# A change to a kernel

A Trainium2 kernel in Tile. Each change is traced through the code before it is run; then its result is given, and at the end why.

## The inputs

From the reference program:

~~~python
D_MODEL = 1024
BATCH = 1
SEQ = 2048
DEPTH = 1
DEC_BATCH = 8
DEC_SEQ = 8
PAST_LEN = 16384
PAGE_SIZE = 128
MIX_WIDTH = D_MODEL
RET_HEADS = 4
RET_DK = (MIX_WIDTH // 2) // RET_HEADS
RET_DV = RET_DK
RET_W = RET_HEADS * RET_DK
HG_HEADS = 4
HG_DK = (MIX_WIDTH - RET_W) // HG_HEADS
HG_DV = HG_DK
HG_W = HG_HEADS * HG_DK
IN_COLS = 4 * RET_W + 4 * HG_W
D_FF = 4 * D_MODEL
CHUNK = 64
ROPE_BASE = 10000.0
NORM_EPS = 1e-6
kernel_name = "retnet_hgrn2_parallel_heads_step"
_drawn_inputs = setup_inputs
def setup_inputs(seed: int = 0) -> dict:
    key = jax.random.key(seed)
    ks = jax.random.split(key, 16)
    f32 = jnp.float32
    nrm = lambda k, shape, s: jax.random.normal(k, shape, f32) * s
    return {
        "x_prompt": nrm(ks[0], (BATCH, SEQ, D_MODEL), 1.0),
        "x_sample": nrm(ks[1], (DEC_BATCH, DEC_SEQ, D_MODEL), 1.0),
        "state_ret": nrm(ks[2], (DEPTH, DEC_BATCH, RET_HEADS, RET_DK, RET_DV), 0.3),
        "state_hgrn": nrm(ks[3], (DEPTH, DEC_BATCH, HG_HEADS, HG_DK, HG_DV), 0.3),
        "norm_mix_w": 1.0 + nrm(ks[4], (DEPTH, D_MODEL), 0.02),
        "w_in": nrm(ks[5], (DEPTH, D_MODEL, IN_COLS), D_MODEL ** -0.5),
        "ret_norm_w": 1.0 + nrm(ks[6], (DEPTH, RET_DV), 0.02),
        "hgrn_norm_w": 1.0 + nrm(ks[7], (DEPTH, HG_DV), 0.02),
        "lb_logits": nrm(ks[8], (DEPTH + 1, HG_W), 0.5),
        "w_out": nrm(ks[9], (DEPTH, MIX_WIDTH, D_MODEL), MIX_WIDTH ** -0.5),
        "norm_ffn_w": 1.0 + nrm(ks[10], (DEPTH, D_MODEL), 0.02),
        "w_up": nrm(ks[11], (DEPTH, D_MODEL, D_FF), D_MODEL ** -0.5),
        "w_down": nrm(ks[12], (DEPTH, D_FF, D_MODEL), D_FF ** -0.5),
        "final_norm_w": 1.0 + nrm(ks[13], (D_MODEL,), 0.02),
    }
def setup_inputs(seed=0):
    import zlib
    import numpy as np
    out = dict(_drawn_inputs(seed))
    spreads = {}
    factors = {'ret_norm_w': 6.779, 'hgrn_norm_w': 6.822, 'norm_ffn_w': 3.486, 'final_norm_w': 2.737}
    for name, (base, spread) in spreads.items():
        noise = np.random.default_rng([zlib.crc32(name.encode()), seed]).standard_normal(out[name].shape)
        drawn = base * np.exp(spread * noise) if base else spread * noise
        out[name] = __import__('jax').numpy.asarray(drawn.astype(out[name].dtype))
    for name, factor in factors.items():
        out[name] = (out[name] * factor).astype(out[name].dtype)
    return out
~~~

## The kernel

This version passes the check below. Parts that the changes do not touch are left out, as marked.

~~~python
from collections import deque
from contextlib import ExitStack
import numpy as np
import concourse.bass as bass
from concourse import mybir
F32 = mybir.dt.float32
F32R = mybir.dt.float32r
U8 = mybir.dt.uint8
AF = mybir.ActivationFunctionType
ALU = mybir.AluOpType
P = 128
D = 1024
KB = D // P
# ... lines 14 to 16 left out
NS = NSEQ * SLEN
PAST = 16384
H = 4
DK = 128
FF = 4096
# ... lines 22 to 28 stand in the diff
GROUPS = ((NS, 0, 640), (0, 640, 640), (0, 1280, 768))
NT = NS + SEQ
WT = 1024
N_IN, N_OUT, N_UP, N_DN = 32, 8, 32, 32
W_OUT0 = N_IN
W_UP0 = W_OUT0 + N_OUT
W_DN0 = W_UP0 + N_UP
NW = W_DN0 + N_DN
C_ID = 0
C_RM = C_ID + P
C_RS = C_RM + H * P
C_GQ = C_RS + H * P
C_GS = C_GQ + H * P
C_KS = C_GS + H * NS
C_KSS = C_KS + H
C_SM = C_KSS + H
NCONST = C_SM + NSEQ
V_MIX, V_FFN, V_FIN, V_RN, V_HN, V_LB = 0, 8, 16, 24, 25, 26
NVEC = V_LB + 2 * H
def constants():
# ... lines 49 to 53 left out
    same = (s // SLEN == t // SLEN) & (s < NS) & (t < NS)
    for h, g in enumerate(GAM):
        dec = np.where(s <= t, g ** np.maximum(t - s, 0), 0.0) * sc
        c[:, C_RM + h * P:C_RM + (h + 1) * P] = dec
        c[:, C_RS + h * P:C_RS + (h + 1) * P] = np.where(same, dec, 0.0)
# ... lines 59 to 74 left out
    cs = np.zeros((P, 2, NT), np.float32)
# ... lines 76 to 85 left out
def lay_out_weights(w_in, w_out, w_up, w_down):
# ... lines 87 to 89 left out
    for part, p in in_blocks():
# ... lines 91 to 98 left out
    wo = w_out.reshape(2, H, P, KB, P)
    for ps in (range(0, H - 1), range(H - 1, H)):
        bl = [wo[kind, p, :, n] for n in range(KB) for p in ps for kind in (1, 0)]
# ... lines 102 to 104 left out
    wu = w_up.reshape(KB, P, FF // P, P)
# ... lines 106 to 114 left out
class Kernel:
    def __init__(self, tc, I, O):
        self.tc, self.nc, self.I, self.O = tc, tc.nc, I, O
        self.sides = deque()
    def tick(self):
        while self.sides:
            try:
                next(self.sides[0])
                return
            except StopIteration:
                self.sides.popleft()
    def flush(self):
        while self.sides:
            for _ in self.sides.popleft():
# ... lines 129 to 143 stand in the diff
            self.wts[j] = (hi, lo)
            self.w_next += 1
        return self.wts[i]
    def next_weight(self):
        i = self.w_use
        self.w_use += 1
        r = self.weight(i)
        self.wts.pop(i - 4, None)
        return r
    def take(self, n):
        out = []
        for _ in range(n):
            if not self.blocks:
                hi, lo = self.next_weight()
# ... lines 158 to 179 stand in the diff
    def rsqrt(self, out, src, scratch, eps):
        self.nc.scalar.activation(scratch, src, AF.Ln, bias=eps)
        self.nc.scalar.activation(out, scratch, AF.Exp, scale=-0.5)
    def sigmoid(self, out, src):
        self.nc.scalar.activation(out, src, AF.Sigmoid)
        with self.tc.high_priority():
            self.tc.keep_in_program_order(self.nc.scalar.preload_act_table_set("natural_log_exp_and_others"))
    def mm(self, cols=512):
        return self.pm.tile([P, 512], F32, tag="mm", name="mm")[:, :cols]
    def build(self):
        nc, tc, I = self.nc, self.tc, self.I
        with ExitStack() as ctx:
# ... lines 192 to 197 stand in the diff
            self.w_next = self.w_use = 0
# ... lines 199 to 210 stand in the diff
            self.ones_d = cp.tile([P, P], F32, name="ones_d")
            self.ones_h = cp.tile([P, P], F32, name="ones_h")
            nc.vector.memset(self.ones_d, 1.0 / D)
            nc.vector.memset(self.ones_h, 1.0 / DK)
            eps = cp.tile([P, 2], F32, name="eps")
            nc.vector.memset(eps[:, 0:1], EPS)
            nc.vector.memset(eps[:, 1:2], EPS * DK)
            self.eps, self.eps_h = eps[:, 0:1], eps[:, 1:2]
            self.con, self.vec, self.msk = con, vec, msk
            self.ident = con[:, C_ID:C_ID + P]
            gs = []
            off = 0
            for ns, p0, n in GROUPS:
                g = type("G", (), {})()
                g.ns, g.p0, g.n, g.T, g.off = ns, p0, n, ns + n, off
                off += g.T
                nch = n // C
                first = nch // 2
# ... lines 229 to 239 stand in the diff
            nc.gpsimd.memset(self.reset, 1.0)
            nc.gpsimd.memset(self.reset[:, P:].rearrange("p (c t) -> p c t", t=SLEN)[:, :, 0:1], 0.0)
            self.S = cp.tile([P, 2 * H, P], F32, name="S")
            self.AT = [cp.tile([P, 3, P], F32, name=f"AT{i}") for i in range(2)]
            for a in self.AT:
# ... lines 245 to 248 left out
            for i, g in enumerate(gs):
                if i:
                    self.sides.append(self.finish(gs[i - 1]))
                self.mix(g)
                self.out_proj(g)
# ... lines 254 to 261 stand in the diff
        t = cp.tile([P, 6, H], F32, name="lbt")
        self.lb = cp.tile([P, H], F32, name="lb")
        self.a1 = cp.tile([P, H], F32, name="a1")
        self.na1 = cp.tile([P, H], F32, name="na1")
        mx, e0, e1, sm = t[:, 0], t[:, 1], t[:, 2], t[:, 3]
        nc.vector.tensor_tensor(out=mx, in0=l0, in1=l1, op=ALU.max)
        nc.vector.tensor_tensor(out=t[:, 4], in0=l0, in1=mx, op=ALU.subtract)
        nc.vector.tensor_tensor(out=t[:, 5], in0=l1, in1=mx, op=ALU.subtract)
        nc.scalar.activation(t[:, 1:3], t[:, 4:6], AF.Exp)
        nc.vector.tensor_tensor(out=sm, in0=e0, in1=e1, op=ALU.add)
        nc.vector.reciprocal(sm, sm)
        nc.vector.tensor_tensor(out=self.lb, in0=e0, in1=sm, op=ALU.mult)
# ... lines 274 to 280 stand in the diff
    def mean_sq(self, g, sq_sum):
        T2 = g.T // 2
        out = []
        for hf in range(2):
            ps = self.mm(T2)
            self.nc.tensor.matmul(ps, self.ones_d, sq_sum[:, hf * T2:(hf + 1) * T2], start=True, stop=True)
            out.append(ps)
        return out
    def add_square(self, g, acc, src):
        nc, T = self.nc, g.T
        t = self.get()
        nc.scalar.activation(t[:, :T], src[:, :T], AF.Square)
        if acc is None:
            return t
        nc.gpsimd.tensor_tensor(out=acc[:, :T], in0=acc[:, :T], in1=t[:, :T], op=ALU.add)
        return acc
# ... lines 297 to 334 stand in the diff
            if prev is not None:
                self.gates(g, prev)
            self.project(g, p, b)
            self.flush()
            self.sides.append(self.mixer(g, p, b))
            prev = b
# ... lines 341 to 368 stand in the diff
            xs, q = self.get(), self.get()
            nc.scalar.copy(self.v2(xs, g)[0:64], pj[64:128])
            nc.scalar.copy(self.v2(xs, g)[64:128], pj[0:64])
            nc.vector.tensor_tensor(out=self.v2(q, g), in0=pj, in1=self.v2(g.cos, g), op=ALU.mult)
            nc.gpsimd.tensor_tensor(out=xs[:, :T], in0=xs[:, :T], in1=g.sin[:, :T], op=ALU.mult)
            nc.vector.tensor_tensor(out=q[:, :T], in0=q[:, :T], in1=xs[:, :T], op=ALU.add)
# ... lines 375 to 383 stand in the diff
                for kb in range(KB):
                    hh, hl = g.h[kb]
                    cols = slice((kb % 4) * 256, (kb % 4 + 1) * 256)
                    wh, wl = w[kb // 4][0][:, cols], w[kb // 4][1][:, cols]
# ... lines 388 to 405 stand in the diff
        return out
    def sample_queries(self, g, q):
        for i in range(2):
            z = g.qm[i][:, 32 * i:32 * i + 4 * 136].rearrange("p (s r) -> p s r", r=136)[:, :, 0:SLEN]
            self.nc.gpsimd.tensor_copy(z, q[:, 32 * i:32 * i + 32].rearrange("p (s r) -> p s r", r=SLEN))
    def sample_out(self, g, po, v, AT, s0):
        nc = self.nc
        nc.tensor.matmul(po[:, 0:P], v, AT, start=True, stop=False)
        for i in range(2):
            for s in range(4):
                nc.tensor.matmul(po[:, 0:P], s0[i][:, s * P:(s + 1) * P], g.qm[i][:, s * P:(s + 1) * P],
                                 start=False, stop=i == 1 and s == 3)
    def sample_update(self, v, kt, s0, which, h, decay):
        nc = self.nc
        dst = self.O["ret_s"] if which == 0 else self.O["hg_s"]
        for i in range(2):
            vm = self.get()
            v3 = vm[:, :512].rearrange("p (s v) -> p s v", v=P)
            m = self.con[:, C_SM + 4 * i:C_SM + 4 * i + 4]
            nc.vector.tensor_tensor(out=v3, in0=v.unsqueeze(1).to_broadcast([P, 4, P]),
                                    in1=m.unsqueeze(2).to_broadcast([P, 4, P]), op=ALU.mult)
            ps = self.mm()
            nc.tensor.matmul(ps, kt, vm[:, :512], start=True, stop=True)
            st = s0[i][:, :512]
            st3 = st.rearrange("p (s v) -> p s v", v=P)
            if which == 0:
                nc.vector.scalar_tensor_tensor(out=st, in0=st, scalar=decay, in1=ps, op0=ALU.mult, op1=ALU.add)
            else:
                nc.gpsimd.tensor_tensor(out=st3, in0=st3, in1=decay[:, 4 * i:4 * i + 4].unsqueeze(2).to_broadcast([P, 4, P]), op=ALU.mult)
                nc.vector.tensor_tensor(out=st, in0=st, in1=ps, op=ALU.add)
            nc.sync.dma_start(dst[4 * i:4 * i + 4, h].rearrange("s d v -> d s v"), st3)
    def transposes(self, src, cols, scale=None):
        nc = self.nc
        out = self.get()
        for i in range(0, len(cols), 3):
            part = cols[i:i + 3]
            ps = self.mm(len(part) * P)
            for j, c in enumerate(part):
                nc.tensor.transpose(ps[:, j * P:(j + 1) * P], src[:, c], self.ident)
            dst = out[:, i * P:(i + len(part)) * P]
            if scale is None:
# ... lines 447 to 452 stand in the diff
        return (0 if g.ns and seg[0] == 0 else a), g.ns + C * (seg[-1] + 1)
    def mixer(self, g, p, b):
        nc, T, n0 = self.nc, g.T, g.ns
        con, msk = self.con, self.msk
        n = g.n // C
        q, k, f = b["q"], b["k"], b["f"]
        rq, rk = b["rq"], b["rk"]
        cols = [slice(n0 + C * c, n0 + C * (c + 1)) for c in range(n)]
        lf, bb = self.get(), self.get()
        nc.scalar.activation(lf[:, :T], f[:, :T], AF.Ln)
        for c in cols:
            nc.vector.tensor_tensor_scan(out=bb[:, c], data0=self.reset[:, :C], data1=lf[:, c], initial=0.0,
                                         op0=ALU.mult, op1=ALU.add)
        if n0:
            nc.vector.tensor_tensor_scan(out=bb[:, :NS], data0=self.reset[:, P:], data1=lf[:, :NS], initial=0.0,
                                         op0=ALU.mult, op1=ALU.add)
        def blocks(x, w, a):
            return x[:, a:T].rearrange("p (n h m) -> p n h m", h=2, m=w)
        def level(w):
            a = 0 if w < SLEN else n0
            dd, qk = self.get(), self.get()
            nb = (T - a) // (2 * w)
            B4, D4, Q4 = blocks(bb, w, a), blocks(dd, w, a), blocks(qk, w, a)
            mid = B4[:, :, 0, w - 1:w].to_broadcast([P, nb, w])
            nc.gpsimd.tensor_tensor(out=D4[:, :, 0, :], in0=mid, in1=B4[:, :, 0, :], op=ALU.subtract)
            nc.gpsimd.tensor_tensor(out=D4[:, :, 1, :], in0=B4[:, :, 1, :], in1=mid, op=ALU.subtract)
            nc.scalar.activation(dd[:, a:T], dd[:, a:T], AF.Exp)
# ... lines 480 to 486 stand in the diff
                for j, c in enumerate(seg):
# ... lines 488 to 531 stand in the diff
            nc.gpsimd.tensor_tensor(out=kd[:, a:e].rearrange("p (n m) -> p n m", m=w),
                                    in0=b3[:, :, w - 1:w].to_broadcast([P, (e - a) // w, w]), in1=b3, op=ALU.subtract)
# ... lines 534 to 550 stand in the diff
        )
        o = [self.get(), self.get()]
        g.o[p] = o
        todo = []
        for i, seg in enumerate(g.segs):
            a, e = self.seg_cols(g, seg)
            po = [self.po.tile([P, 512], F32, tag="po", name="po") for _ in range(2)]
            if a == 0 and n0:
# ... lines 559 to 565 stand in the diff
                yield
                self.sample_out(g, po[1], b["vs"][1], self.ATs, s0)
                last = eb[:, :NS].rearrange("p (s j) -> p s j", j=SLEN)[:, :, SLEN - 1]
                self.sample_update(b["vs"][1], kts_h, s0, 1, p, last)
# ... lines 570 to 581 stand in the diff
                    psS = ps[:, hd * P:(hd + 1) * P]
                    if first:
                        nc.vector.tensor_copy(S, psS)
                    else:
                        dec = eb[:, cols[c].stop - 1:cols[c].stop] if hd else GAM[p] ** C
                        nc.vector.scalar_tensor_tensor(out=S, in0=S, scalar=dec, in1=psS, op0=ALU.mult, op1=ALU.add)
                for t in todo:
                    t()
                todo = []
                yield
# ... lines 592 to 599 stand in the diff
        sq, og = self.get(), self.get()
        nc.scalar.activation(sq[:, :n], po[:, :n], AF.Square)
        nc.vector.tensor_tensor(out=og[:, :n], in0=po[:, :n], in1=gate[:, a:e], op=ALU.mult)
        def rest():
            ps = self.mm(n)
            nc.tensor.matmul(ps, self.ones_h, sq[:, :n], start=True, stop=True)
# ... lines 606 to 621 stand in the diff
            pj = self.proj(g, self.take(2 * (H - 1)), acts)
            acc = self.get()
# ... lines 624 to 631 stand in the diff
            nc.vector.tensor_tensor(out=self.v2(acc, g), in0=pj, in1=self.v2(acc, g), op=ALU.add)
            wf = self.vec[:, V_FFN + n:V_FFN + n + 1]
# ... lines 634 to 650 stand in the diff
    def up(self, g):
        nc, T = self.nc, g.T
        u = []
        for _ in range(4):
            pj = self.proj(g, self.take(KB), g.h2)
            r, hi, lo = self.get(), self.getr(), self.getr()
            nc.scalar.activation(self.v2(r, g), pj, AF.Relu)
            nc.scalar.activation(hi[:, :T], r[:, :T], AF.Square)
            nc.vector.tensor_tensor(out=r[:, :T], in0=r[:, :T], in1=r[:, :T], op=ALU.mult)
# ... lines 660 to 707 stand in the diff
    from concourse.bass_utils import run_bass_kernel_spmd as _run
    a = {k: np.asarray(v) for k, v in inputs.items()}
    x = np.concatenate([a["x_sample"].reshape(NS, D), a["x_prompt"].reshape(SEQ, D)], 0)
    parts, off = [], 0
    for ns, p0, n in GROUPS:
        T = ns + n
        parts.append(x[off:off + T].T.reshape(KB, P, T).transpose(1, 0, 2).reshape(P, KB * T))
        off += T
    con, msk, cs = constants()
    col = lambda v: v.reshape(-1, P).T
    lbl = a["lb_logits"].reshape(2 * H, DK).T
    vec = np.concatenate([col(a["norm_mix_w"]), col(a["norm_ffn_w"]), col(a["final_norm_w"]),
                          col(a["ret_norm_w"]), col(a["hgrn_norm_w"]), lbl], 1)
    arrays = {
# ... lines 722 to 725 left out
        "vec": vec,
        "con": con,
        "msk": msk,
        "cs": cs,
    }
    arrays = {k: np.ascontiguousarray(v) for k, v in arrays.items()}
    outs = {
        "y": (P, KB * NT),
        "ret_p": (H, DK, DK),
        "hg_p": (H, DK, DK),
        "ret_so": (NSEQ, H, DK, DK),
# ... lines 737 to 739 left out
    I = {k: nc.dram_tensor(k, v.shape, mybir.dt.from_np(v.dtype), kind="ExternalInput").ap() for k, v in arrays.items()}
    O = {k: nc.dram_tensor(k, s, F32, kind="ExternalOutput").ap() for k, s in outs.items()}
# ... lines 742 to 746 left out
    rows, off = [], 0
    for ns, p0, n in GROUPS:
        T = ns + n
# ... lines 750 to 760 left out
~~~

## The check

Each version is built for the chip and then run in the instruction-level simulator with its race detector on. The run must end, and the outputs must be finite and agree with the reference within bounds. A version can fail by a data race, a semaphore race, a deadlock, NaN or inf, wrong values, a read of memory that it has not written, or a refusal by the build. The simulator fills memory that was never written with NaN and refuses most reads of bytes that still belong to an earlier tile. Tile gives a tile its slot at its first write; tiles of one tag take their slots in the order in which the code first writes them, while other ready work may be reordered; a deadlock over slots is found when the kernel is built.

## Change 1, to the kernel above

~~~diff
--- before.py
+++ after.py
@@ -22,7 +22,8 @@
 EPS = 1e-6
 C = 128
 SLAB = 768
-NSLAB = 52
+NSLAB = 46
+NLD = 6
 LEVELS = (64, 32, 16, 8, 4, 2)
 NLV = len(LEVELS) + 2
 GAM = [1.0 - 2.0 ** (-5.0 - h) for h in range(H)]
@@ -129,15 +130,17 @@
                 pass
     def get(self, dt=F32):
         return self.sl.tile([P, SLAB], dt, tag="slab", name="slab")
+    def load(self):
+        return self.ld.tile([P, SLAB], F32, tag="ld", name="ld")
     def getr(self):
         return self.get(F32R)
     def weight(self, i):
-        while self.w_next < min(i + 1 + self.ahead, len(GROUPS) * NW):
+        while self.w_next < min(i + 1 + self.ahead, len(self.stream)):
             j = self.w_next
             raw = self.wp.tile([P, WT], F32, tag="raw", name="raw", bufs=2)
             hi = self.wp.tile([P, WT], F32R, tag="hi", name="hi")
             lo = self.wp.tile([P, WT], F32R, tag="lo", name="lo")
-            self.nc.sync.dma_start(raw, self.I["w"][self.order[j % NW]])
+            self.nc.sync.dma_start(raw, self.I["w"][self.stream[j]])
             self.nc.scalar.copy(hi, raw)
             eng = self.nc.gpsimd if j % 4 else self.nc.vector
             eng.tensor_tensor(out=lo, in0=raw, in1=hi.bitcast(F32), op=ALU.subtract)
@@ -158,22 +161,20 @@
                 self.blocks.extend((hi[:, k * P:(k + 1) * P], lo[:, k * P:(k + 1) * P]) for k in range(WT // P))
             out.append(self.blocks.popleft())
         return out
-    def proj(self, g, blocks, acts):
+    def proj(self, g, blocks, acts, halves=(0, 1)):
         T2 = g.T // 2
         pj = self.pj.tile([P, 2, 512], F32, tag="pj", name="pj")
         n = len(blocks)
         for j, ((wh, wl), (ah, al)) in enumerate(zip(blocks, acts)):
             for q, (w, a) in enumerate(((wh, ah), (wh, al), (wl, ah))):
-                for hf in range(2):
+                for hf in halves:
                     self.nc.tensor.matmul(
                         pj[:, hf, :T2], w, a[:, hf * T2:(hf + 1) * T2],
                         start=j == 0 and q == 0, stop=j == n - 1 and q == 2)
-            if j < n - 1 and j % 3 == 2:
-                self.tick()
-        self.tick()
+            self.tick()
         return pj[:, :, :T2]
     def cut(self, src, hi, lo, T):
-        self.nc.scalar.copy(hi[:, :T], src[:, :T])
+        self.tc.keep_in_program_order(self.nc.scalar.copy(hi[:, :T], src[:, :T]))
         self.nc.vector.tensor_tensor(out=lo[:, :T], in0=src[:, :T], in1=hi.bitcast(F32)[:, :T], op=ALU.subtract)
     def v2(self, slab, g):
         return slab[:, :g.T].rearrange("p (h t) -> p h t", h=2)
@@ -192,6 +193,8 @@
             cp = ctx.enter_context(tc.tile_pool(name="cp", bufs=1))
             self.wp = ctx.enter_context(tc.tile_pool(name="wp", bufs=3))
             self.sl = ctx.enter_context(tc.tile_pool(name="sl", bufs=NSLAB))
+            self.ld = ctx.enter_context(tc.tile_pool(name="ld", bufs=NLD))
+            self.small = ctx.enter_context(tc.tile_pool(name="small", bufs=2))
             self.pj = ctx.enter_context(tc.tile_pool(name="pj", bufs=2, space=bass.MemoryType.PSUM))
             self.pm = ctx.enter_context(tc.tile_pool(name="pm", bufs=2, space=bass.MemoryType.PSUM))
             self.po = ctx.enter_context(tc.tile_pool(name="po", bufs=2, space=bass.MemoryType.PSUM))
@@ -199,12 +202,13 @@
             self.ahead = 2
             self.wts = {}
             self.blocks = deque()
-            self.order = list(range(W_UP0))
+            order = list(range(W_UP0))
             up = [[W_UP0 + 4 * f + i for i in range(4)] for f in range(8)]
             dn = [[W_DN0 + 4 * f + i for i in range(4)] for f in range(8)]
-            self.order += up[0]
+            order += up[0]
             for f in range(8):
-                self.order += (up[f + 1] if f < 7 else []) + dn[f]
+                order += (up[f + 1] if f < 7 else []) + dn[f]
+            self.stream = order * len(GROUPS) + dn[7]
             con = cp.tile([P, NCONST], F32, name="con")
             vec = cp.tile([P, NVEC], F32, name="vec")
             msk = cp.tile([P, 2 * NLV, P], U8, name="msk")
@@ -229,11 +233,14 @@
                 g.segs = [list(range(first)), list(range(first, nch))]
                 gs.append(g)
             nc.scalar.dma_start(vec, I["vec"])
-            for _ in self.norm_in(gs[0]):
-                pass
+            first = self.norm_in(gs[0])
+            self.weight(0)
+            for _ in range(KB):
+                next(first)
+            self.sides.append(first)
             nc.scalar.dma_start(con, I["con"])
             for i in range(0, 2 * NLV, 4):
-                t = self.get()
+                t = self.load()
                 nc.scalar.dma_start(t[:, :4 * P], I["msk"][:, i * P:(i + 4) * P])
                 nc.gpsimd.tensor_copy(msk[:, i:i + 4], t[:, :4 * P].rearrange("p (m t) -> p m t", t=P))
             self.reset = cp.tile([P, P + NS], F32, name="reset")
@@ -254,8 +261,6 @@
                 self.ffn(g, gs[i + 1] if i + 1 < len(gs) else None)
             nc.sync.dma_start(self.O["ret_p"].rearrange("h d v -> d h v"), self.S[:, :H])
             nc.sync.dma_start(self.O["hg_p"].rearrange("h d v -> d h v"), self.S[:, H:])
-            for _ in self.finish(gs[-1]):
-                pass
     def lower_bounds(self, cp):
         nc = self.nc
         l0, l1 = self.vec[:, V_LB:V_LB + H], self.vec[:, V_LB + H:V_LB + 2 * H]
@@ -274,7 +279,7 @@
         nc.vector.tensor_scalar(out=self.a1, in0=self.lb, scalar1=-1.0, scalar2=1.0, op0=ALU.mult, op1=ALU.add)
         nc.vector.tensor_scalar(out=self.na1, in0=self.a1, scalar1=-1.0, scalar2=None, op0=ALU.mult)
     def x_block(self, g, kb):
-        s = self.get()
+        s = self.load()
         o = KB * g.off + kb * g.T
         self.nc.sync.dma_start(s[:, :g.T], self.I["x"][:, o:o + g.T])
         return s
@@ -297,38 +302,46 @@
     def norm_in(self, g):
         nc, T, T2 = self.nc, g.T, g.T // 2
         acc = None
+        g.h = []
         for kb in range(KB):
-            x = self.x_block(g, kb)
+            x, hi, lo = self.x_block(g, kb), self.getr(), self.getr()
+            w = self.vec[:, V_MIX + kb:V_MIX + kb + 1]
+            nc.scalar.activation(hi[:, :T], x[:, :T], AF.Copy, scale=w)
+            nc.vector.scalar_tensor_tensor(out=lo[:, :T], in0=x[:, :T], scalar=w, in1=hi.bitcast(F32)[:, :T],
+                                           op0=ALU.mult, op1=ALU.subtract)
             acc = self.add_square(g, acc, x)
-            yield
-        for _ in range(3):
+            g.h.append((hi, lo))
+            yield
+        cs = self.I["cs"].rearrange("p (a t) -> p a t", a=2)
+        g.cos, g.sin = self.load(), self.load()
+        nc.sync.dma_start(g.cos[:, :T], cs[:, 0, g.off:g.off + T])
+        nc.sync.dma_start(g.sin[:, :T], cs[:, 1, g.off:g.off + T])
+        for _ in range(4):
             yield
         rs, ln = self.get(), self.get()
         for hf, ps in enumerate(self.mean_sq(g, acc)):
             sl = slice(hf * T2, (hf + 1) * T2)
             self.rsqrt(rs[:, sl], ps, ln[:, sl], self.eps)
-        g.h = []
-        for kb in range(KB):
-            x = self.x_block(g, kb)
-            t, hi, lo = self.get(), self.getr(), self.getr()
-            nc.vector.scalar_tensor_tensor(
-                out=t[:, :T], in0=x[:, :T], scalar=self.vec[:, V_MIX + kb:V_MIX + kb + 1], in1=rs[:, :T],
-                op0=ALU.mult, op1=ALU.mult)
-            self.cut(t, hi, lo, T)
-            g.h.append((hi, lo))
-            if kb % 2:
-                yield
+        g.rs = rs
+        yield
+        g.starts = ([0] if g.ns else []) + [g.ns + C * c for c in range(g.n // C)]
+        g.rt = self.small.tile([P, 2, 8], F32, tag="rt", name="rt")
+        for i in range(0, len(g.starts), 3):
+            part = g.starts[i:i + 3]
+            ps = self.mm(len(part) * P)
+            for j, c in enumerate(part):
+                nc.tensor.matmul(ps[:, j * P:(j + 1) * P], acc[:, c:c + C], self.ones_d, start=True, stop=True)
+            m = len(part)
+            self.rsqrt(g.rt[:, 0, i:i + m], ps.rearrange("p (c t) -> p c t", t=P)[:, :, 0], g.rt[:, 1, i:i + m], self.eps)
+        for t in (g.cos, g.sin):
+            nc.gpsimd.tensor_tensor(out=t[:, :T], in0=t[:, :T], in1=rs[:, :T], op=ALU.mult)
     def mix(self, g):
-        nc, T = self.nc, g.T
-        cs = self.I["cs"].rearrange("p (a t) -> p a t", a=2)
-        g.cos, g.sin = self.get(), self.get()
-        nc.sync.dma_start(g.cos[:, :T], cs[:, 0, g.off:g.off + T])
-        nc.sync.dma_start(g.sin[:, :T], cs[:, 1, g.off:g.off + T])
+        nc = self.nc
         if g.ns:
             g.qm = [self.get(), self.get()]
             for q in g.qm:
                 nc.gpsimd.memset(q, 0.0)
-        g.o = {}
+        g.o, g.oc = {}, {}
         prev = None
         for p in range(H):
             b = {}
@@ -341,28 +354,35 @@
         self.gates(g, prev)
     def block(self, g):
         return self.proj(g, self.take(KB), g.h)
+    def normed(self, g, pj):
+        z = self.get()
+        self.nc.vector.tensor_tensor(out=self.v2(z, g), in0=pj, in1=self.v2(g.rs, g), op=ALU.mult)
+        return z[:, :g.T]
     def gates(self, g, b):
         for key, col in (("gh", V_HN), ("gr", V_RN)):
-            pj = self.block(g)
+            z = self.normed(g, self.block(g))
             sg, q = self.get(), self.get()
-            self.sigmoid(self.v2(sg, g), pj)
-            self.nc.vector.scalar_tensor_tensor(out=self.v2(q, g), in0=pj, scalar=self.vec[:, col:col + 1], in1=self.v2(sg, g),
+            self.sigmoid(sg[:, :g.T], z)
+            self.nc.vector.scalar_tensor_tensor(out=q[:, :g.T], in0=z, scalar=self.vec[:, col:col + 1], in1=sg[:, :g.T],
                                                 op0=ALU.mult, op1=ALU.mult)
             b[key] = q
     def project(self, g, p, b):
         nc, T = self.nc, g.T
         pj = self.block(g)
-        sg, f, k = self.get(), self.get(), self.get()
-        self.sigmoid(self.v2(sg, g), pj)
-        nc.vector.tensor_scalar(out=f[:, :T], in0=sg[:, :T], scalar1=self.a1[:, p:p + 1], scalar2=self.lb[:, p:p + 1],
+        if p == 0 and g.p0 == 0:
+            self.flush()
+        sg = self.normed(g, pj)
+        f, k = self.get(), self.get()
+        self.sigmoid(sg, sg)
+        nc.vector.tensor_scalar(out=f[:, :T], in0=sg, scalar1=self.a1[:, p:p + 1], scalar2=self.lb[:, p:p + 1],
                                 op0=ALU.mult, op1=ALU.add)
-        nc.gpsimd.tensor_scalar(out=k[:, :T], in0=sg[:, :T], scalar1=self.na1[:, p:p + 1], scalar2=self.a1[:, p:p + 1],
+        nc.gpsimd.tensor_scalar(out=k[:, :T], in0=sg, scalar1=self.na1[:, p:p + 1], scalar2=self.a1[:, p:p + 1],
                                 op0=ALU.mult, op1=ALU.add)
         b["f"], b["k"] = f, k
-        pj = self.block(g)
+        z = self.normed(g, self.block(g))
         sg, q = self.get(), self.get()
-        self.sigmoid(self.v2(sg, g), pj)
-        nc.vector.tensor_tensor(out=self.v2(q, g), in0=pj, in1=self.v2(sg, g), op=ALU.mult)
+        self.sigmoid(sg[:, :T], z)
+        nc.gpsimd.tensor_tensor(out=q[:, :T], in0=z, in1=sg[:, :T], op=ALU.mult)
         b["q"] = q
         for key in ("rq", "rk"):
             pj = self.block(g)
@@ -375,9 +395,8 @@
             b[key] = q
         w = [self.next_weight(), self.next_weight()]
         b["vs"], b["vc"] = None, []
-        starts = ([0] if g.ns else []) + [g.ns + C * c for c in range(g.n // C)]
-        for i0 in range(0, len(starts), 3):
-            part = starts[i0:i0 + 3]
+        for i0 in range(0, len(g.starts), SLAB // 256):
+            part = g.starts[i0:i0 + SLAB // 256]
             pj = self.pj.tile([P, 2, 512], F32, tag="pj", name="pjv").rearrange("p a b -> p (a b)")
             v = self.get()
             for i, s in enumerate(part):
@@ -388,18 +407,21 @@
                     for q, (a, ww) in enumerate(((hh, wh), (hh, wl), (hl, wh))):
                         nc.tensor.matmul(pj[:, i * 256:(i + 1) * 256], a[:, s:s + C], ww,
                                          start=kb == 0 and q == 0, stop=kb == KB - 1 and q == 2)
-                self.tick()
+                    if kb % 4 == 3:
+                        self.tick()
                 pair = (v[:, i * 256:i * 256 + P], v[:, i * 256 + P:(i + 1) * 256])
                 if g.ns and s == 0:
                     b["vs"] = pair
                 else:
                     b["vc"].append(pair)
-            nc.scalar.copy(v[:, :256 * len(part)], pj[:, :256 * len(part)])
+            for i in range(len(part)):
+                cc = slice(i * 256, (i + 1) * 256)
+                nc.scalar.activation(v[:, cc], pj[:, cc], AF.Copy, scale=g.rt[:, 0, i0 + i:i0 + i + 1])
     def sample_states(self, which, h):
         out = []
         src = self.I["ret_s"] if which == 0 else self.I["hg_s"]
         for i in range(2):
-            s = self.get()
+            s = self.load()
             self.nc.sync.dma_start(s[:, :512].rearrange("p (s v) -> p s v", v=P),
                                    src[4 * i:4 * i + 4, h].rearrange("s d v -> d s v"))
             out.append(s)
@@ -447,6 +469,7 @@
                 nc.scalar.copy(dst, ps)
             else:
                 nc.scalar.activation(dst, ps, AF.Copy, scale=scale)
+            yield
         return [out[:, i * P:(i + 1) * P] for i in range(len(cols))]
     def seg_cols(self, g, seg):
         a = g.ns + C * seg[0]
@@ -480,7 +503,7 @@
             nc.vector.tensor_tensor(out=Q4[:, :, 0, :], in0=D4[:, :, 0, :], in1=blocks(k, w, a)[:, :, 0, :], op=ALU.mult)
             nc.vector.tensor_tensor(out=Q4[:, :, 1, :], in0=D4[:, :, 1, :], in1=blocks(q, w, a)[:, :, 1, :], op=ALU.mult)
             return qk
-        def scores(i, lhs, rhs):
+        def kept(i, lhs, rhs):
             for seg, at in zip(g.segs, self.AT):
                 m = len(seg)
                 ps = self.mm(m * P)
@@ -488,44 +511,68 @@
                     nc.tensor.matmul(ps[:, j * P:(j + 1) * P], lhs[:, cols[c]], rhs[:, cols[c]], start=True, stop=True)
                 nc.vector.copy_predicated(at[:, :m], msk[:, i].unsqueeze(1).to_broadcast([P, m, P]),
                                           ps.rearrange("p (c t) -> p c t", t=P))
+                yield
             if n0 and (i >= len(LEVELS) or LEVELS[i] < SLEN):
                 ps = self.mm(P)
                 nc.tensor.matmul(ps, lhs[:, :P], rhs[:, :P], start=True, stop=True)
                 nc.vector.copy_predicated(self.ATs, msk[:, NLV + i], ps)
+                yield
+        def corners(w, qk):
+            nb = P // (2 * w)
+            for seg, at in zip(g.segs, self.AT):
+                m = len(seg)
+                ps = self.mm(m * nb * w)
+                for j, c in enumerate(seg):
+                    for r in range(nb):
+                        s0 = cols[c].start + 2 * w * r
+                        nc.tensor.matmul(ps[0:w, (r * m + j) * w:(r * m + j + 1) * w], qk[:, s0:s0 + w], qk[:, s0 + w:s0 + 2 * w],
+                                         start=True, stop=True)
+                for r in range(nb):
+                    nc.scalar.copy(at[2 * w * r:2 * w * r + w, :m, 2 * w * r + w:2 * w * (r + 1)],
+                                   ps[0:w, r * m * w:(r + 1) * m * w].rearrange("p (c t) -> p c t", t=w))
+                yield
+        def ret_scores():
+            for seg in g.segs:
+                m, c0 = len(seg), seg[0] * P
+                ps = self.mm(m * P)
+                for j, c in enumerate(seg):
+                    nc.tensor.matmul(ps[:, j * P:(j + 1) * P], rk[:, cols[c]], rq[:, cols[c]], start=True, stop=True)
+                nc.vector.tensor_tensor(out=atr[:, c0:c0 + m * P].rearrange("p (c t) -> p c t", t=P), in0=ps.rearrange("p (c t) -> p c t", t=P),
+                                        in1=con[:, C_RM + p * P:C_RM + (p + 1) * P].unsqueeze(1).to_broadcast([P, m, P]), op=ALU.mult)
+                yield
+            if n0:
+                ps = self.mm(P)
+                nc.tensor.matmul(ps, rk[:, :P], rq[:, :P], start=True, stop=True)
+                nc.vector.tensor_tensor(out=ats, in0=ps, in1=con[:, C_RS + p * P:C_RS + (p + 1) * P], op=ALU.mult)
+                yield
         qk = {0: level(LEVELS[0])}
         yield
-        scores(NLV - 1, k, q)
+        atr = self.get()
+        ats = self.get()[:, :P] if n0 else None
+        yield from ret_scores()
         qk[1] = level(LEVELS[1])
+        yield
+        yield from kept(NLV - 1, k, q)
         nc.gpsimd.tensor_tensor(out=f[:, :T], in0=f[:, :T], in1=q[:, :T], op=ALU.mult)
-        yield
-        scores(0, qk[0], qk[0])
         qk[2] = level(LEVELS[2])
         yield
-        atr = self.get()
-        for seg in g.segs:
-            m, c0 = len(seg), seg[0] * P
-            ps = self.mm(m * P)
-            for j, c in enumerate(seg):
-                nc.tensor.matmul(ps[:, j * P:(j + 1) * P], rk[:, cols[c]], rq[:, cols[c]], start=True, stop=True)
-            nc.vector.tensor_tensor(out=atr[:, c0:c0 + m * P].rearrange("p (c t) -> p c t", t=P), in0=ps.rearrange("p (c t) -> p c t", t=P),
-                                    in1=con[:, C_RM + p * P:C_RM + (p + 1) * P].unsqueeze(1).to_broadcast([P, m, P]), op=ALU.mult)
-        if n0:
-            ps = self.mm(P)
-            nc.tensor.matmul(ps, rk[:, :P], rq[:, :P], start=True, stop=True)
-            nc.vector.tensor_tensor(out=atr[:, n * P:(n + 1) * P], in0=ps, in1=con[:, C_RS + p * P:C_RS + (p + 1) * P], op=ALU.mult)
-        for i in range(3, len(LEVELS)):
-            qk[i] = level(LEVELS[i])
-            yield
-            scores(i - 2, qk[i - 2], qk[i - 2])
-        ktr = self.transposes(rk, cols, con[:, C_KS + p:C_KS + p + 1])
-        if n0:
-            kts_r = self.transposes(rk, [slice(0, P)], con[:, C_KSS + p:C_KSS + p + 1])[0]
+        yield from corners(LEVELS[0], qk[0])
+        qk[3] = level(LEVELS[3])
+        yield
+        yield from corners(LEVELS[1], qk[1])
+        qk[4] = level(LEVELS[4])
         nc.gpsimd.tensor_tensor(out=rq[:, n0:T].rearrange("p (c t) -> p c t", t=C), in0=rq[:, n0:T].rearrange("p (c t) -> p c t", t=C),
                                 in1=con[:, C_GQ + p * P:C_GQ + (p + 1) * P].unsqueeze(1).to_broadcast([P, n, C]), op=ALU.mult)
         if n0:
             nc.gpsimd.tensor_tensor(out=rq[:, :NS], in0=rq[:, :NS], in1=con[:, C_GS + p * NS:C_GS + (p + 1) * NS], op=ALU.mult)
         yield
-        scores(len(LEVELS) - 2, qk[len(LEVELS) - 2], qk[len(LEVELS) - 2])
+        ktr = yield from self.transposes(rk, cols, con[:, C_KS + p:C_KS + p + 1])
+        if n0:
+            kts_r = (yield from self.transposes(rk, [slice(0, P)], con[:, C_KSS + p:C_KSS + p + 1]))[0]
+        yield from kept(2, qk[2], qk[2])
+        qk[5] = level(LEVELS[5])
+        yield
+        yield from kept(3, qk[3], qk[3])
         eb, kd = self.get(), self.get()
         for a, e, w in ((n0, T, C),) + (((0, n0, SLEN),) if n0 else ()):
             b3 = bb[:, a:e].rearrange("p (n m) -> p n m", m=w)
@@ -534,17 +581,14 @@
         nc.scalar.activation(kd[:, :T], kd[:, :T], AF.Exp)
         nc.vector.tensor_tensor(out=kd[:, :T], in0=kd[:, :T], in1=k[:, :T], op=ALU.mult)
         nc.scalar.activation(eb[:, :T], bb[:, :T], AF.Exp)
-        yield
-        i = len(LEVELS) - 1
-        scores(i, qk[i], qk[i])
         nc.gpsimd.tensor_tensor(out=q[:, :T], in0=q[:, :T], in1=eb[:, :T], op=ALU.mult)
         yield
-        scores(NLV - 2, k, f)
-        yield
-        kth = self.transposes(kd, cols)
+        yield from kept(NLV - 2, k, f)
+        yield from kept(4, qk[4], qk[4])
+        kth = yield from self.transposes(kd, cols)
         if n0:
-            kts_h = self.transposes(kd, [slice(0, P)])[0]
-        yield
+            kts_h = (yield from self.transposes(kd, [slice(0, P)]))[0]
+        yield from kept(5, qk[5], qk[5])
         heads = (
             (0, self.S[:, p], rq, ktr, lambda i, c: atr[:, c * P:(c + 1) * P]),
             (1, self.S[:, H + p], q, kth, lambda i, c: self.AT[i][:, c - g.segs[i][0]]),
@@ -559,7 +603,7 @@
                 s0 = self.sample_states(0, p)
                 self.sample_queries(g, rq)
                 yield
-                self.sample_out(g, po[0], b["vs"][0], atr[:, n * P:(n + 1) * P], s0)
+                self.sample_out(g, po[0], b["vs"][0], ats, s0)
                 self.sample_update(b["vs"][0], kts_r, s0, 0, p, GAM[p] ** SLEN)
                 s0 = self.sample_states(1, p)
                 self.sample_queries(g, q)
@@ -570,12 +614,13 @@
                 yield
             for c in seg:
                 first = g.p0 == 0 and c == 0
-                ps = self.mm(2 * P)
                 for hd, S, qd, kt, at in heads:
                     dst = po[hd][:, cols[c].start - a:cols[c].stop - a]
                     nc.tensor.matmul(dst, b["vc"][c][hd], at(i, c), start=True, stop=first)
                     if not first:
                         nc.tensor.matmul(dst, S, qd[:, cols[c]], start=False, stop=True)
+                yield
+                ps = self.mm(2 * P)
                 for hd, S, qd, kt, at in heads:
                     nc.tensor.matmul(ps[:, hd * P:(hd + 1) * P], kt[c], b["vc"][c][hd], start=True, stop=True)
                 for hd, S, qd, kt, at in heads:
@@ -592,8 +637,12 @@
             for hd in range(2):
                 todo.append(self.gate_norm(g, po[hd], a, e, b["gh" if hd else "gr"], self.eps_h if hd else self.eps, o[hd]))
         yield
+        yield
         for t in todo:
             t()
+            yield
+        if p == H - 1:
+            self.cut_heads(g, p)
     def gate_norm(self, g, po, a, e, gate, eps, o):
         nc = self.nc
         n = e - a
@@ -606,16 +655,17 @@
             self.rsqrt(sq[:, :n], ps, sq[:, :n], eps)
             nc.vector.tensor_tensor(out=o[:, a:e], in0=og[:, :n], in1=sq[:, :n], op=ALU.mult)
         return rest
+    def cut_heads(self, g, p):
+        g.oc[p] = []
+        for hd in (1, 0):
+            hi, lo = self.getr(), self.getr()
+            self.cut(g.o[p][hd], hi, lo, g.T)
+            g.oc[p].append((hi, lo))
     def out_proj(self, g):
         nc, T = self.nc, g.T
-        def cut_heads(p):
-            out = []
-            for hd in (1, 0):
-                hi, lo = self.getr(), self.getr()
-                self.cut(g.o[p][hd], hi, lo, T)
-                out.append((hi, lo))
-            return out
-        acts = [a for p in range(H - 1) for a in cut_heads(p)]
+        for p in range(H - 1):
+            self.cut_heads(g, p)
+        acts = [a for p in range(H - 1) for a in g.oc[p]]
         g.acc, g.h2 = [], []
         for n in range(KB):
             x = self.x_block(g, n)
@@ -624,8 +674,7 @@
             nc.vector.tensor_tensor(out=self.v2(acc, g), in0=pj, in1=self.v2(x, g), op=ALU.add)
             g.acc.append(acc)
         self.flush()
-        acts = cut_heads(H - 1)
-        g.ssum = None
+        acts = g.oc[H - 1]
         for n in range(KB):
             pj = self.proj(g, self.take(2), acts)
             acc, hi, lo = g.acc[n], self.getr(), self.getr()
@@ -634,17 +683,22 @@
             nc.scalar.activation(hi[:, :T], acc[:, :T], AF.Copy, scale=wf)
             nc.vector.scalar_tensor_tensor(out=lo[:, :T], in0=acc[:, :T], scalar=wf, in1=hi.bitcast(F32)[:, :T],
                                            op0=ALU.mult, op1=ALU.subtract)
-            g.ssum = self.add_square(g, g.ssum, acc)
             g.h2.append((hi, lo))
     def scale_residual(self, g):
         nc, T, T2 = self.nc, g.T, g.T // 2
-        yield
-        yield
+        ssum = None
+        for acc in g.acc:
+            ssum = self.add_square(g, ssum, acc)
+            yield
+            yield
+        for _ in range(4):
+            yield
         q = self.get()
-        for hf, ps in enumerate(self.mean_sq(g, g.ssum)):
+        for hf, ps in enumerate(self.mean_sq(g, ssum)):
             nc.vector.tensor_scalar(out=q[:, hf * T2:(hf + 1) * T2], in0=ps, scalar1=EPS, scalar2=None, op0=ALU.add)
         for acc in g.acc:
             nc.gpsimd.tensor_tensor(out=acc[:, :T], in0=acc[:, :T], in1=q[:, :T], op=ALU.mult)
+            yield
             yield
         g.r = self.get()
         nc.vector.reciprocal(g.r[:, :T], q[:, :T])
@@ -660,48 +714,72 @@
             nc.gpsimd.tensor_tensor(out=lo[:, :T], in0=r[:, :T], in1=hi.bitcast(F32)[:, :T], op=ALU.subtract)
             u.append((hi, lo))
         return u
-    def down(self, g, u):
+    def down(self, g, u, halves=(0, 1)):
         nc = self.nc
         for n2 in range(4):
             hi, lo = self.next_weight()
             for j in range(2):
                 cols = [slice(f * 256 + j * P, f * 256 + (j + 1) * P) for f in range(4)]
-                pj = self.proj(g, [(hi[:, c], lo[:, c]) for c in cols], u)
-                acc = g.acc[2 * n2 + j]
-                nc.vector.tensor_tensor(out=self.v2(acc, g), in0=pj, in1=self.v2(acc, g), op=ALU.add)
+                pj = self.proj(g, [(hi[:, c], lo[:, c]) for c in cols], u, halves)
+                acc = self.v2(g.acc[2 * n2 + j], g)
+                sl = slice(halves[0], halves[-1] + 1)
+                nc.vector.tensor_tensor(out=acc[:, sl], in0=pj[:, sl], in1=acc[:, sl], op=ALU.add)
     def ffn(self, g, nxt):
         self.sides.append(self.scale_residual(g))
         u = self.up(g)
         for f in range(8):
-            if f == 6 and nxt is not None:
-                self.sides.append(self.norm_in(nxt))
             u2 = self.up(g) if f < 7 else None
             if f == 0:
                 self.flush()
-            self.down(g, u)
+            if f == 7 and nxt is None:
+                self.flush()
+                self.down(g, u, (0,))
+                self.sides.append(self.finish(g, (0,)))
+                self.down(g, u, (1,))
+                self.flush()
+                for _ in self.finish(g, (1,)):
+                    pass
+            else:
+                if f == 7:
+                    self.sides.append(self.norm_in(nxt))
+                self.down(g, u)
             u = u2
         self.flush()
-    def finish(self, g):
-        nc, T, T2 = self.nc, g.T, g.T // 2
+    def finish(self, g, halves=(0, 1)):
+        nc, T2 = self.nc, g.T // 2
+        c0, c1 = halves[0] * T2, (halves[-1] + 1) * T2
+        one = len(halves) == 1
+        pss = [self.mm(T2)] if one else None
         ssum = None
-        for acc in g.acc:
-            ssum = self.add_square(g, ssum, acc)
-            yield
+        for n, acc in enumerate(g.acc):
+            t = self.get()
+            nc.scalar.activation(t[:, c0:c1], acc[:, c0:c1], AF.Square)
+            if one:
+                nc.tensor.matmul(pss[0], self.ones_d, t[:, c0:c1], start=n == 0, stop=n == KB - 1)
+            elif n:
+                nc.gpsimd.tensor_tensor(out=ssum[:, c0:c1], in0=ssum[:, c0:c1], in1=t[:, c0:c1], op=ALU.add)
+            else:
+                ssum = t
+            yield
+            if not one:
+                yield
         r2, t = self.get(), self.get()
-        nc.scalar.activation(r2[:, :T], g.r[:, :T], AF.Square)
-        yield
-        for hf, ps in enumerate(self.mean_sq(g, ssum)):
+        nc.scalar.activation(r2[:, c0:c1], g.r[:, c0:c1], AF.Square)
+        if not one:
+            for _ in range(4):
+                yield
+            pss = self.mean_sq(g, ssum)
+        for hf, ps in zip(halves, pss):
             sl = slice(hf * T2, (hf + 1) * T2)
             nc.vector.tensor_tensor(out=r2[:, sl], in0=ps, in1=r2[:, sl], op=ALU.mult)
             self.rsqrt(t[:, sl], r2[:, sl], r2[:, sl], self.eps)
-        nc.vector.tensor_tensor(out=t[:, :T], in0=t[:, :T], in1=g.r[:, :T], op=ALU.mult)
+        nc.vector.tensor_tensor(out=t[:, c0:c1], in0=t[:, c0:c1], in1=g.r[:, c0:c1], op=ALU.mult)
         for n, acc in enumerate(g.acc):
-            nc.vector.scalar_tensor_tensor(out=acc[:, :T], in0=acc[:, :T], scalar=self.vec[:, V_FIN + n:V_FIN + n + 1],
-                                           in1=t[:, :T], op0=ALU.mult, op1=ALU.mult)
-            o = KB * g.off + n * T
-            nc.sync.dma_start(self.O["y"][:, o:o + T], acc[:, :T])
-            if n % 2:
-                yield
+            nc.vector.scalar_tensor_tensor(out=acc[:, c0:c1], in0=acc[:, c0:c1], scalar=self.vec[:, V_FIN + n:V_FIN + n + 1],
+                                           in1=t[:, c0:c1], op0=ALU.mult, op1=ALU.mult)
+            o = KB * g.off + n * g.T
+            nc.sync.dma_start(self.O["y"][:, o + c0:o + c1], acc[:, c0:c1])
+            yield
 def kernel(**inputs):
     import concourse.bacc as _bacc
     import concourse.tile as _tile
~~~

### Trace

1. Hunks in order.
   - `NSLAB` goes 52→46, and `load()` adds tag `ld` with 6 slots of the same 3072 bytes. `small` adds tag `rt`.
   - `weight` follows `self.stream`, which has an extra `dn[7]` at its end.
   - `proj` takes `halves` and ticks after every block. `cut` pins its copy in program order.
   - `build` starts `norm_in(gs[0])` early and leaves its tail as a side.
   - `norm_in` cuts x*w without the norm. It makes `g.rs` and `g.rt`, and scales cos and sin.
   - `normed`, `gates` and `project` apply the norm after projection. V copies use `g.rt`.
   - `transposes` becomes a generator.
   - `mixer` gets `kept`, `corners`, `ret_scores`, `ats` and more yields. `cut_heads` moves.
   - `scale_residual`, `down`, `ffn` and `finish` change yields and handle halves.

2. SBUF bytes per partition.
   - Slabs plus loads: 52*3072 = 159744. Weights: (2+3+3)*4096 = 32768. `con`: 1936*4 = 7744. `vec`: 160. `msk`: 2048. Ones: 1024. `eps`: 32. `reset`: 768. `S`: 4096. `AT`: 3072. `ATs`: 512, if it is one 128-column tile (its line is left out). Bounds: 192. That is 212160.
   - `small` adds 2*64 = 128, giving 212288 against about 212,800. It fits, and growth over the passing kernel is only 128 bytes.
   - PSUM tags are unchanged: pj 4 banks, pm 2, po 2.

3. Weight stream. `order` holds 40+32+32 = 104 entries, equal to NW, so the third group ends on `dn[7]`. The first half-`down` consumes indices 308..311 and the second 312..315, which are the appended `dn[7]`. The `ahead` limit is `len(self.stream)` = 316, so nothing runs past the end.

4. Are `g.rs`, `g.rt` and `g.starts` set before use in group 0? Eight `next(first)` calls reach the eighth yield, so all of `g.h` exists. The first `block` then ticks 8 times: cos/sin, three empty yields, `rs`, then `rt` and the end. Even if fewer ticks came, `if p == 0 and g.p0 == 0: self.flush()` stands before `self.normed(g, pj)`. p0 is 0 only for group 0 (0, 640, 1280). Later groups are drained by the flush ending `ffn`.

5. Is the deferred norm algebraically complete?
   - Gates, f and q go through `normed`. Rope multiplies pj and its swapped copy by cos*rs and sin*rs.
   - V has tokens on partitions. `acc[:, c:c+C]` as the stationary operand with `ones_d` gives the token mean on each output partition. Column 0 of each 128-column block feeds rsqrt, and `scale=g.rt[:, 0, i0+i:...]` is [P,1].
   - The last start in group 0 is 576, ending at 704 = T. All consumers are covered.

6. `corners`. For w=64, nb=1 and columns reach 3*64 = 192; for w=32, nb=2 and they reach 192 again.
   - The matmul gives [w,w]: first half as s, second half as t. The copy puts it at partitions 2wr and columns 2wr+w. Destinations start at 0 for w=64, and at 0 and 64 for w=32.
   - Each matmul is its own start/stop group, so the cleared written-bits the Trainium skill describes per bank and quadrant harm nothing already complete.
   - Could stale cells of the previous head remain in `AT`? These full off-diagonal blocks are rewritten for each head, and the other levels are still masked in.
   - In group 0, columns 0:64 of a w>=8 `qk` stay unwritten. `corners` reads from `cols[c].start` on, and the sample branch of `kept` only runs for w=4, 2 and the diagonals.

7. Mixer ordering. `kept(NLV-1, k, q)` precedes `f *= q`; `level(LEVELS[5])` precedes `q *= eb`; `ret_scores` precedes the rescaling of `rq`; rk is transposed unscaled. All `transposes` calls shown use `yield from`. `S` is read by the output matmul before the later update, with a yield between, and only one mixer is active because of `self.flush()` before each append.

8. Slot deadlock: do 46 slabs suffice? The tightest place is group 0, p=3, with mixer 2 as the side.
   - Base: h 16, rs 1, qm 2, o[0..1] 4 = 23.
   - Available ticks are 16 (gates) + 32 (f, q, rq, rk) + 12 (V) = 60. Mixer yields come to about 53.
   - Tick 24: bb, eb, kd, atr, ats, ktr, kts_r and two qk are 9; q, k, f, rq, gh, gr and 2 V slabs are 8; z, f, k of head 3 are 3. Total 43.
   - Tick 32: 23 + 7 temporaries + 1 qk + 6 + 5 = 42.
   - Sample update near tick 38: 23 + o 2 + 6 + 7 + 3 + vm 1 = 42.
   - Between segments near tick 45: 23 + 2 + 10 + four sq/og + 4 = 43.
   - V phase: about 41 or 42.
   Two or three slots remain at worst, and a consumed temporary is freed by earlier instructions.

9. Other slab peaks.
   - FFN: h2 16, acc 8, u 8, u2 8, r, g.r or q: 42.
   - `norm_in` during the last `down`: u 8, acc 8, g.r 1, h 16 and a few temporaries, under 40.
   - Out-projection at mixer tick 36: qm 2, oc 12, acc 3, about 14 of mixer, near 31; h is already free.
   - `finish` of the previous group during p=0: 16+1+10 plus head tiles, about 35.

10. `ld` slots. cos and sin stay through a mix; two pairs of sample states make 6 at most. x and mask loads are consumed at once. During out-projection cos and sin are done, so x tiles fit beside 4 states.

11. Half-width ending. `proj` with `(0,)` writes only bank 0 of pj, and `down` reads `pj[:, 0:1]`; the second call reads `1:2`. `finish(g, (0,))` holds one mm tile across yields as a PSUM accumulation; no other side runs then, and pj uses other banks. It reads acc columns 0:384 while the second `down` writes 384:768. `t`, `r2` and the output DMA use the same c0:c1, so no unwritten column is read. `cut_heads(g, 3)` runs at the mixer's end and `flush` precedes `g.oc[H - 1]`.

12. Operand rules. GpSimd's new multiplies use z, sg, cos and rs, all in SBUF. `normed` takes one PSUM input. `AF.Copy` with a per-partition scale into F32R is a form already used in `out_proj`. `ret_scores` writes `ats` before `sample_out` reads it.

13. Weighing: the riskiest new thing is 46 slabs shared among more finely interleaved work; the counts of step 8 close it at about 43. The riskiest new read, `g.rs`, is closed by the flush in `project`. No fault was found, so a pass is expected, with remaining doubt on slot counting and the unseen lines.

Verdict before the run: it passes the check (chance of passing: 77 in 100).

### Result

The version passed the check.

## Why change 1 passed

A near version deadlocked:

~~~text
DeadlockException: Deadlock detected!
Tile slab_7587 (needed by I-7591, InstTensorTensor from kernel.py::710) is waiting for a slot of tag 'slab' (without tag= or offset=, a tile's tag is its name) of pool 'sl' (bufs=52); all of that tag's slots are held by slab_3604, slab_3680, slab_3753, slab_3864, slab_3958, slab_4032, slab_4092, slab_4133, slab_4154, slab_4155, slab_4172, slab_4173, slab_4190, slab_4191, slab_4208, slab_4209, slab_4232, slab_4233, slab_4250, slab_4251, slab_4268, slab_4269, slab_4286, slab_4287, slab_4614, slab_7035, slab_7036, slab_7097, slab_7098, slab_7159, slab_7160, slab_7221, slab_7222, slab_7474, slab_7 [cut]
[cut]
~~~

From that version to this one (the hunks that bear on the fault; 7 others are left out):

~~~diff
--- before.py
+++ after.py
@@ -23,5 +23,6 @@
 C = 128
 SLAB = 768
-NSLAB = 52
+NSLAB = 46
+NLD = 6
 LEVELS = (64, 32, 16, 8, 4, 2)
 NLV = len(LEVELS) + 2
@@ -725,6 +729,4 @@
         u = self.up(g)
         for f in range(8):
-            if f == 6 and nxt is not None:
-                self.sides.append(self.norm_in(nxt))
             u2 = self.up(g) if f < 7 else None
             if f == 0:
@@ -739,4 +741,6 @@
                     pass
             else:
+                if f == 7:
+                    self.sides.append(self.norm_in(nxt))
                 self.down(g, u)
             u = u2
~~~

The easiest place to break is `norm_in(nxt)` overlapping the feed-forward part, because its 16 `g.h` tiles stay live through the next mix. Here it starts only under `if f == 7:`, where `u2` is `None`. Every `up` that reads `g.h2` precedes it, so those 16 slots can come back. Live then: `u` 8, `g.acc` 8, `g.r` 1, `g.h` 16, the square sum 1, `rs` and `ln` 2. That makes 36 plus short-lived squares, against `NSLAB = 46`.

The near version appended it at `f == 6`, before `self.up(g)`. The printed holders before `slab_7474` read as 8 `g.acc`, 16 `g.h2`, `g.r` and 8 `u`, which is 33. The first `proj` of that `up` ticks 8 times, giving 16 `g.h` tiles and the square sum: 50. Then `r` and `hi` fill 52, and `lo` waits. That matches `slab_7587`, wanted by an `InstTensorTensor` at kernel.py::710, likely the `lo` subtract in `up`. The list is cut after its 34th name, `slab_7474`, so the last 18 holders, and the part each name plays, are inferred.

The rule, shown by the message, is that a tile waits for a slot while its tag's slots are all held. Here `g.h2` awaits later projections of that same `up`. At 46 slots the old placement would be tighter still (not run).

On a chip. No chip run of this version is shown, and a pass in the simulator leaves that open.

The trace in hindsight. Step 9 decided it: "`norm_in` during the last `down`: u 8, acc 8, g.r 1, h 16 and a few temporaries, under 40" recounts to 36 plus squares. It neither quotes `if f == 7:` nor names the move from `f == 6`. Step 13 looked for the riskiest slot use in the mixer counts of step 8 instead.

Recounted: 212288 bytes, 316 stream entries, 60 ticks, 53 mixer yields, 42 slabs in the feed-forward part.

The pass settles the doubt over 46 slabs and 6 loads for the build. Step 2 rested on the left-out `ATs` line, and step 8's live sets are partly estimates.

To carry over. When a prefetching generator shares a pool tag with the phase it overlaps, count its lasting tiles together with that phase's live ones from the point of the append on, those the phase takes afterwards included. Check whether the phase's inputs are already past their last reader there.
